# A change to a kernel

A Trainium2 kernel in raw Bass. Each change is traced through the code before it is run; then its result is given, and at the end why.

## The inputs

From the reference program:

~~~python
D_MODEL = 1024
BATCH = 1
SEQ = 1024
DEPTH = 1
DEC_BATCH = 8
DEC_SEQ = 8
PAST_LEN = 2048
PAGE_SIZE = 128
N_HEADS = 8
NOPE_DIM = 64
ROPE_DIM = 32
V_HEAD = 64
Q_LORA = 384
KV_LORA = 256
ATTN_WIDTH = N_HEADS * V_HEAD
CONV_CH = 512
CONV_K = 31
IN_WIDTH = Q_LORA + KV_LORA + ROPE_DIM + 2 * CONV_CH
MIX_WIDTH = ATTN_WIDTH + CONV_CH
D_FF = ((8 * D_MODEL // 3 + 255) // 256) * 256
PLE_DIM = 256
ROPE_THETA = 10000.0
Q_BLOCK = 128
EPS = 1e-6
NEG_INF = -1e30
SCALE = 1.0 / math.sqrt(NOPE_DIM + ROPE_DIM)
kernel_name = "hymba_conformer_mla_decoder_step"
F32 = jnp.float32
_drawn_inputs = setup_inputs
def setup_inputs(seed: int = 0) -> dict:
    key = jax.random.key(seed)
    ks = iter(jax.random.split(key, 48))
    def nrm(shape, scale=1.0):
        return jax.random.normal(next(ks), shape, F32) * scale
    def gain(n):
        return 1.0 + nrm((DEPTH, n), 0.05)
    n_pages = PAST_LEN // PAGE_SIZE
    n_used = DEC_BATCH * n_pages
    n_pool = n_used + n_used // 4
    page_table = jax.random.permutation(next(ks), n_pool)[:n_used].reshape(DEC_BATCH, n_pages).astype(jnp.int32)
    return {
        "x_prompt": nrm((BATCH, SEQ, D_MODEL)),
        "x_sample": nrm((DEC_BATCH, DEC_SEQ, D_MODEL)),
        "cache_ckv": nrm((DEPTH, n_pool, PAGE_SIZE, KV_LORA)),
        "cache_kpe": nrm((DEPTH, n_pool, PAGE_SIZE, ROPE_DIM)),
        "state_conv": nrm((DEPTH, DEC_BATCH, CONV_K - 1, CONV_CH), 0.5),
        "page_table": page_table,
        "p_prompt": nrm((DEPTH, BATCH, SEQ, PLE_DIM)),
        "p_sample": nrm((DEPTH, DEC_BATCH, DEC_SEQ, PLE_DIM)),
        "norm_mix": gain(D_MODEL),
        "w_in": nrm((DEPTH, D_MODEL, IN_WIDTH), D_MODEL ** -0.5),
        "q_lora_norm": gain(Q_LORA),
        "w_uq": nrm((DEPTH, Q_LORA, N_HEADS * (NOPE_DIM + ROPE_DIM)), Q_LORA ** -0.5),
        "kv_norm": gain(KV_LORA),
        "w_uk": nrm((DEPTH, KV_LORA, N_HEADS * NOPE_DIM), KV_LORA ** -0.5),
        "w_uv": nrm((DEPTH, KV_LORA, N_HEADS * V_HEAD), KV_LORA ** -0.5),
        "q_nope_norm": gain(NOPE_DIM),
        "k_nope_norm": gain(NOPE_DIM),
        "q_pe_norm": gain(ROPE_DIM),
        "k_pe_norm": gain(ROPE_DIM),
        "conv_w": nrm((DEPTH, CONV_K, CONV_CH), CONV_K ** -0.5),
        "conv_b": nrm((DEPTH, CONV_CH), 0.02),
        "conv_ln_g": gain(CONV_CH),
        "conv_ln_b": nrm((DEPTH, CONV_CH), 0.02),
        "norm_out_attn": gain(ATTN_WIDTH),
        "norm_out_conv": gain(CONV_CH),
        "w_out": nrm((DEPTH, MIX_WIDTH, D_MODEL), MIX_WIDTH ** -0.5),
        "norm_ffn": gain(D_MODEL),
        "w_gate": nrm((DEPTH, D_MODEL, D_FF), D_MODEL ** -0.5),
        "w_up": nrm((DEPTH, D_MODEL, D_FF), D_MODEL ** -0.5),
        "w_down": nrm((DEPTH, D_FF, D_MODEL), D_FF ** -0.5),
        "norm_ple": gain(D_MODEL),
        "w_ple_gate": nrm((DEPTH, D_MODEL, D_MODEL), D_MODEL ** -0.5),
        "w_ple_proj": nrm((DEPTH, PLE_DIM, D_MODEL), PLE_DIM ** -0.5),
    }
def setup_inputs(seed=0):
    import zlib
    import numpy as np
    out = dict(_drawn_inputs(seed))
    spreads = {}
    factors = {'q_pe_norm': 6.385,
     'conv_ln_b': 5.203,
     'norm_ple': 8.0,
     'q_nope_norm': 4.556,
     'k_nope_norm': 3.422}
    for name, (base, spread) in spreads.items():
        noise = np.random.default_rng([zlib.crc32(name.encode()), seed]).standard_normal(out[name].shape)
        drawn = base * np.exp(spread * noise) if base else spread * noise
        out[name] = __import__('jax').numpy.asarray(drawn.astype(out[name].dtype))
    for name, factor in factors.items():
        out[name] = (out[name] * factor).astype(out[name].dtype)
    return out
~~~

## The kernel

This version passes the check below. Parts that the changes do not touch are left out, as marked.

~~~python
from contextlib import ExitStack, contextmanager
import numpy as np
import concourse.bass as bass
from concourse import mybir
P = 128
DM = 1024
SEQ = 1024
NSEQ, TQ = 8, 8
NS = NSEQ * TQ
PAST, PAGE = 2048, 128
NPAGE = PAST // PAGE
NH, DN, DR, DV = 8, 64, 32, 64
# ... lines 13 to 15 left out
HIST = CK - 1
INW = QL + KL + DR + 2 * CC
DFF = 2816
PLE = 256
EPS = 1e-6
SCALE = 1.0 / float(np.sqrt(np.float32(DN + DR)))
NEG = -1e30
TILES = SEQ // P
NT = TILES + 1
NTOK = SEQ + NS
KC = DM // P
LC = KL // P
CCH = CC // P
HALF = 512
GROUPS = DFF // (2 * P)
KT = DFF // P // 2
DN_PRODUCTS = ["P1", "P6", "P7", "P5", "P4", "P3", "P2"]
DN_SAMPLE = {"P1": 0, "P2": 0, "P3": 1}
DN_STEPS = [step for p in DN_PRODUCTS for k in range(KT) for step in
            [(p, k)] + ([("B12", k)] if p == "P3" and k in (0, 2, 4, 6, 8) else []) + ([("B12", k + 1)] if p == "P3" and k == KT - 2 else [])]
DN_LEFT = {"P1": 0, "P2": 1, "P4": 2, "P5": 3, "P6": 4, "P7": 5, "P3": 6}
DN_RIGHT = {"P5": 0, "P7": 1, "P4": 2, "P6": 3}
DN_PLAIN = {"P1": (0, 0), "B12": (0, 1), "P2": (1, 0), "P3": (1, 1)}
DN_BANKS = {p: ((6, 7, 2, 5), (3, 4, 1, 0))[i % 2] for i, p in enumerate(DN_PRODUCTS)}
DN_S_BANK = {"P1": 0, "P3": 6, "P2": 3}
DN_ADDS = {"P1": [(0, 0), (0, 1), (1, 0), (1, 1)], "P6": [(0, 1), (1, 0), (1, 1)], "P7": [(1, 0), (1, 1)], "P5": [(0, 1), (1, 1)],
           "P4": [(1, 0)], "P3": [(0, 1)], "P2": [(0, 0)]}
DN_TILES = [(p, t) for p in DN_PRODUCTS for t in (["s"] if p in DN_SAMPLE else []) + list(range(4))]
DN_EVAC = {tile: i + 1 for i, tile in enumerate(DN_TILES)}
DN_DONE = {tile: i + 1 for i, tile in enumerate(tile for tile in DN_TILES if tile[1] != 3)}
DN_RING, DN_LEAD = 6, 3
STEPS = TILES * NH // 2
# ... lines 48 to 54 stand in the diff
PAIRS = DFF // P
TH = NTOK // 2
TC = TH // 2
KH = KC // 2
GATE_LOADS = 64
SUM_PARTS = {"a": (0, 224), "b": (224, 352), "c": (352, 480), "d": (480, TH)}
PARTS = {"A": (0, TC), "B": (TC, TH)}
PRODUCTS = ["P1", "P2", "P6", "P5", "P7", "P3", "P4"]
NP = len(PRODUCTS)
LEFT = {"P1": "A11", "P6": "S2", "P2": "A12", "P5": "S1", "P7": "S3", "P3": "S4", "P4": "A22"}
RIGHT = {"P1": "B11", "P6": "T2", "P2": "B21", "P5": "T1", "P7": "T3", "P3": "B22", "P4": "T4"}
PRODUCT_BANK = {"P1": 0, "P2": 2, "P6": 4, "P5": 6, "P7": 0, "P3": 2, "P4": 4}
FIRST_PRODUCTS = [(0, "P1"), (0, "P2"), (1, "P1"), (1, "P2"), (0, "P3"), (0, "P6"), (0, "P5"), (0, "P7"), (0, "P4"),
                  (1, "P6"), (1, "P5"), (1, "P7"), (1, "P3"), (1, "P4")]
FIRST_LEFT = [(0, "A11"), (0, "A12"), (0, "S2"), (1, "A11"), (1, "A12"), (0, "S4"), (0, "S1"), (0, "S3"), (0, "A22"),
              (1, "S2"), (1, "S1"), (1, "S3"), (1, "S4"), (1, "A22")]
FIRST_RESULTS = [(0, "C11"), (1, "C11"), (0, "U2"), (0, "V5"), (0, "C22"), (0, "U3"), (0, "C12"), (0, "C21"),
                 (1, "U2"), (1, "V5"), (1, "C22"), (1, "U3"), (1, "C12"), (1, "C21")]
RESULTS = ["C11", "U2", "V5", "C22", "U3", "C12", "C21"]
FIRST_SUMS = [(0, "S3"), (0, "S1"), (0, "S2"), (0, "S4"), (1, "S3"), (1, "S1"), (1, "S2"), (1, "S4")]
HIGH_B = ["B11A", "B11B", "B21A", "B21B", "B22A", "T2A", "B22B", "T2B", "T1A", "T1B", "T3A", "T3B", "T4A", "T4B"]
B_DVE = ["low B11A", "low B11B", "low B21A", "T1a", "T2a", "low B21B", "T1b", "T3a", "T2b", "T3b", "T4a",
         "T1c", "T2c", "T3c", "low B22A", "T1d", "T2d", "T3d", "low B22B", "T4b", "low T2A", "T4c", "T4d", "low T2B",
         "low T1A", "low T1B", "low T3A", "low T3B", "low T4A", "low T4B"]
LATW = QL + KL + DR
LAT = QL // P + LC
ZCOLS = ((0, QL), (QL, KL + DR))
GBLOCKS = [(0, 256), (256, 384), (640, 448)]
GTILES = [2, 5, NT]
UNITS = [(0, 0), (1, 0), (0, 1), (1, 1), (0, 2), (1, 2), (2, 0), (2, 1), (2, 2), (3, 0), (3, 1), (3, 2)]
NU = len(UNITS)
YQ = NSEQ // 4
QC = NH // 2 * TQ
CW = NH // 2 * DN + 2 * QC
# ... lines 89 to 106 left out
class Chain:
# ... lines 108 to 114 left out
    def loop(self, count, per):
        before = self.n
        with self.eng.Fori(0, count) as i:
# ... lines 118 to 120 left out
        self.base, self.n = 0, before + count * per
def build(nc, A, O):
    ctx = ExitStack()
    with ctx:
# ... lines 125 to 129 left out
        ident = sb("ident", [P, P])
# ... lines 131 to 301 left out
        kpeT = R.take(P)
# ... lines 303 to 317 left out
        cw_hi, cw_hi_r = R.take_split("cw_hi", LC, 2, CW)
        _, cw_lo_r = R.take_split("cw_lo", LC, 2, CW)
# ... lines 320 to 322 left out
        kpe = [R.take(NPAGE, DR), kpe1]
# ... lines 324 to 442 left out
        ps = ctx.enter_context(nc.psum_tensor("ps", [P, 8, 512], F32))
        S = {}
        def s_(name):
            if name not in S:
                S[name] = sem(name)
            return S[name]
# ... lines 449 to 463 left out
            return k + 1 + k // 2 + 1
        def long_count(k):
            return k + 1 + (k + 1) // 2
        def s_view(g, k):
            return ps[:, 2 * (k % 2):2 * (k % 2) + 2, :].rearrange("p a n -> p (a n)") if g else ps[:, 4, :]
        def prob_of(g, k):
            return prob[k % 2] if g else prob_s
        def nmax_of(g, k):
            _, _, i, hp = unit_of(g, k)
            return st(120 + 2 * i + hp)
        def sum_at(c, g, i=0, hp=0):
            return 136 + 16 * (c % 2) + 8 * g + 2 * (i % 4) + hp
        def pT_blocks(at, step, count):
            return arena[0:P, at:at + count * step].rearrange("p (j c) -> p j c", c=step)[:, :, 0:P]
        def pT0_at(c, hp):
            return cw_end + hp * PT0 if c == 0 else (lo_at if hp == 0 else 0)
        def pT_short(c, hp, i):
            return pT_blocks(pT0_at(c, hp) + i * P, 384, i + 1)
        def pT_wide(hp, i):
            return pT_blocks(pT_at[hp] + (i - 4) * P, 512, 4)
        def pT_long(hp, i):
            return pT_blocks(pT_at[hp] + 4 * 512 + (i - 4) * P, 384, i - 3)
        def pT_row(c, hp, g, j):
            at = pT0_at(c, hp) + j * 512 if g == 0 else pT_at[hp] + j * 512
            return arena[0:P, at:at + 512 - max(j - 4 * g, 0) * P]
        def W_HIGH(name):
            return 1 + W_ORDER.index(name)
        def W_COLS(b):
            return slice(QC, CW) if b % 2 == 0 else slice(0, CW - QC)
        def Q_COLS(b):
            return slice(CW - QC, CW) if b % 2 == 0 else slice(0, QC)
        def OUT_COLS(b):
# ... lines 496 to 501 stand in the diff
            return P if t < TILES else NS
        def nt_act(act, stage, n, src, rows, col, scratch):
            nc.scalar.activation(scratch[0:rows, :], src, ACT.Square,
                                 accum_out=st(col)[0:rows]).then_inc(s_(stage + "_sumsq"), 1)
        def nt_dve_mean(dve, stage, n, rows, col):
            dve.wait_ge(s_(stage + "_sumsq"), n)
            nc.vector.tensor_scalar(st(col + 1)[0:rows], st(col)[0:rows], 1.0 / DM, EPS, ALU.mult,
                                    ALU.add).then_inc(s_(stage + "_ms"), 1)
        def nt_dve_scale(dve, stage, n, src, rows, col, out):
            dve.wait_ge(s_(stage + "_rstd"), n)
            nc.vector.tensor_scalar(out[0:rows, :], src, st(col + 2)[0:rows], None,
                                    ALU.mult).then_inc(s_(stage + "_xn"), 1)
        def nt_pool(pool, stage, n, rows, col):
            pool.wait_ge(s_(stage + "_ms"), n)
            nc.gpsimd.tensor_tensor(st(col + 2)[0:rows], st(col + 1)[0:rows], mhalf[0:rows, 0:1],
                                    ALU.pow).then_inc(s_(stage + "_rstd"), 1)
        def nt_pe(pe, stage, n, rows, src, bank):
            pe.wait_ge(s_(stage + "_xn"), n)
            for k in range(KC):
                last = nc.tensor.transpose(ps[:, bank + k // 4, (k % 4) * P:(k % 4) * P + rows],
                                           src[0:rows, k * P:(k + 1) * P], ident[0:rows, 0:rows])
            last.then_inc(s_(stage + "_xT"), 1)
        def nt_dve_gain(dve, stage, n, rows, bank, gain, out):
            dve.wait_ge(s_(stage + "_xT"), n)
            g0 = COLS[gain][0] if isinstance(gain, str) else gain
            for b in range(2):
                src = ps[:, bank + b, :].rearrange("p (k c) -> p k c", c=P)[:, :, 0:rows]
                g = gcol[:, g0 + 4 * b:g0 + 4 * b + 4].unsqueeze(2).to_broadcast([P, 4, rows])
                last = nc.vector.tensor_tensor(out[:, 4 * b:4 * b + 4, :], src, g, ALU.mult)
            last.then_inc(s_(stage + "_hT"), 1)
        OUT = (2, 6)
# ... lines 533 to 561 left out
        def a_high(name, s):
            return nc.scalar.activation(A_hi[name][1], A_from[s][name], ACT.Copy)
# ... lines 564 to 577 left out
        def _(sp):
# ... lines 579 to 634 left out
            def load_kpe(b, s):
                for g in range(NPAGE):
                    sp.dma_start(kpe[s][:, g, :], A["cache_kpe"][0, bass.ds(page_of(b, g), 1)].rearrange("a p n -> (a p) n"))\
# ... lines 638 to 651 left out
            for b in range(2, NSEQ):
                sp.wait_ge(s_("kpT_done"), 4 * (b - 1))
# ... lines 654 to 656 left out
            sp.wait_ge(s_("kpT_done"), 4 * (NSEQ - 1))
# ... lines 658 to 799 left out
        def _(pool):
            ch = Chain(pool, s_("pool_own"))
            ch.link(nc.gpsimd.memset(ident[:, :], 0.0))
            nc.gpsimd.affine_select(out=ident[:, :], in_=ident[:, :], compare_op=ALU.not_equal, fill=1.0,
# ... lines 804 to 821 left out
            def power(out, ms, count):
                return nc.gpsimd.tensor_tensor(out, ms, mhalf[0:ms.shape[0], 0:count], ALU.pow)
# ... lines 824 to 893 left out
            nc.gpsimd.tensor_copy(ident_r, ident[:, :]).then_inc(s_("self_place"), 1)
# ... lines 895 to 920 left out
            nc.gpsimd.tensor_tensor(cw_lo_r[:, :, :, QC:CW - QC], w_uk[:, :, :].rearrange("p k (a n) -> p k a n", a=2), cw_hi[:, :, :, QC:CW - QC], ALU.subtract)
# ... lines 922 to 926 left out
            nc.gpsimd.tensor_tensor(ident2, ident[:, 0:NS], ident[:, NS:2 * NS], ALU.add).then_inc(s_("self_place"), 1)
# ... lines 928 to 996 left out
        def _(act):
# ... lines 998 to 1005 left out
            def high_x(t):
# ... lines 1007 to 1009 left out
                nc.scalar.activation(hA_hi_r[:, :, t * P:t * P + r], src, ACT.Copy).then_inc(s_("act_high"), 1)
            def high_gw(c, u=slice(0, 2)):
# ... lines 1012 to 1016 left out
                nc.scalar.activation(gw_hi_r[c % 2][:, :, u, :], gw_raw[c % 2][:, :, u, :], ACT.Copy).then_inc(s_("w_high"), 1)
# ... lines 1018 to 1023 left out
            def high_wl(i):
                act.wait_ge(s_("wl_loaded"), 16)
                k = slice(2 * i, 2 * i + 2)
                nc.scalar.activation(wl_hi_r[:, k, :], wl_raw[:, k, :], ACT.Copy).then_inc(s_("w_high"), 1)
            act.wait_ge(s_("pool_consts"), 1)
            nc.scalar.activation(unit_out[:, 0:1], ident[0:1, 0:1], ACT.Sigmoid)
# ... lines 1030 to 1065 left out
            for a in range(2):
                last = nc.scalar.activation(glu_s[:, :, 4 * a:4 * a + 4, 0:HIST],
                                            ps[:, a, 0:CCH * 120].rearrange("p (c b n) -> p c b n", b=4, n=HIST), ACT.Copy)
# ... lines 1069 to 1089 left out
            def high_c(i):
                t, r = SEQ_TILES[i], rows_of(SEQ_TILES[i])
                act.wait_ge(s_("tokens_turned"), NT + i + 1)
                for b, k0, k1 in ((0, 0, QL // P), (1, QL // P, LAT)):
                    src = ps[:, CT_BANK + b, 0:(k1 - k0) * P].rearrange("p (k c) -> p k c", c=P)[:, :, 0:r]
                    last = nc.scalar.activation(cT_hi_r[:, k0:k1, t * P:t * P + r], src, ACT.Copy)
                last.then_inc(s_("act_high"), 1)
            def high_kv(hi, w):
                for k in range(LC):
                    last = nc.scalar.activation(hi[k], w[:, k, :], ACT.Copy)
# ... lines 1100 to 1102 left out
            nc.scalar.activation(glu_s[:, :, :, HIST:HIST + TQ], glu_new.rearrange("p c (b q) -> p c b q", q=TQ), ACT.Copy)\
                .then_inc(s_("hist_ready"), 1)
            act.wait_ge(s_("side_turned"), 3)
            nc.scalar.activation(gout[0:HIST, 0, :], ps[0:HIST, GOUT_BANK, :], ACT.Copy)
            nc.scalar.activation(gout[0:NS, 1, :], ps[0:NS, GOUT_BANK + 1, :], ACT.Copy).then_inc(s_("gout_ready"), 1)
            for t in range(1, NT):
# ... lines 1109 to 1115 left out
                if t == 3:
                    act.wait_ge(s_("wq_loaded"), 16)
                    nc.scalar.activation(wq_hi_r, wq_raw, ACT.Copy).then_inc(s_("w_high"), 1)
# ... lines 1119 to 1128 left out
            def copy_qk(i):
# ... lines 1130 to 1132 left out
                nc.scalar.activation(qh[0:r, :, :].rearrange("p (a h) d -> p a (h d)", a=2), ps[0:r, Q_BANK:Q_BANK + 2, 0:QL],
                                     ACT.Copy).then_inc(s_("qk_copied"), 1)
# ... lines 1135 to 1138 left out
                nc.scalar.activation(kh[0:r, :, 0:DN], ps[0:r, K_BANK, :].rearrange("p (h d) -> p h d", d=DN),
                                     ACT.Copy).then_inc(s_("qk_copied"), 1)
            def kT_copy(i):
# ... lines 1142 to 1145 left out
                nc.scalar.activation(dst, src, ACT.Copy).then_inc(s_("kT_ready"), 1)
            for i in range(NT):
# ... lines 1148 to 1152 left out
                if i >= 1:
                    act.wait_ge(s_("qkv_done"), QKV(i, 3))
                    nc.scalar.activation(V[:, SEQ_TILES[i], :], ps[:, V_BANK, :], ACT.Copy).then_inc(s_("v_ready"), 1)
                    kT_copy(i - 1)
            act.wait_ge(s_("abs_done"), 1)
            nc.scalar.activation(w_ukT, ps[0:DN, 2:6, :].rearrange("p a (h c) -> p (a h) c", c=KL), ACT.Copy).then_inc(s_("abs_ready"), 1)
            kT_copy(NT - 1)
            nc.scalar.activation(unit_out[:, 1:2], ident[0:1, 0:1], ACT.Exp)
            act.wait_ge(s_("qT_ready"), NT)
            def high_qk(c, p):
# ... lines 1163 to 1168 left out
                nc.scalar.activation(v[0:DQ, :], raw.rearrange("p t n -> p (t n)"), ACT.Copy).then_inc(s_("qk_high"), 1)
# ... lines 1170 to 1177 left out
            def out_copy(n):
                act.wait_ge(s_("out_done"), 4 * (n // 2) + (1, 3)[n % 2])
                nc.scalar.activation(oT, ps[:, 7 - n % 2, :], ACT.Copy).then_inc(s_("oT_ready"), 1)
            def long_copy(k):
                _, _, i, hp = unit_of(1, k)
                act.wait_ge(s_("pt_done"), turned(1, k))
                nc.scalar.activation(pT_long(hp, i), ps[:, 6, 0:(i - 3) * P].rearrange("p (j c) -> p j c", c=P), ACT.Copy).then_inc(s_("ptB_ready"), 1)
            def short_act(k):
                c, _, i, hp = unit_of(0, k)
                act.wait_ge(s_("pt_done"), turned(0, k))
                nc.scalar.activation(pT_short(c, hp, i), ps[:, 7, 0:(i + 1) * P].rearrange("p (j c) -> p j c", c=P), ACT.Copy).then_inc(s_("ptB_ready"), 1)
# ... lines 1189 to 1198 left out
            nc.scalar.activation(q_abs, ps[:, 5:5 + LC, :].rearrange("p a (h n) -> p a h n", h=NH), ACT.Copy).then_inc(s_("abs_ready"), 1)
# ... lines 1200 to 1205 left out
                    expo(0, k + 1)
                if k % 2 == 1:
                    short_act(k)
                if k + 2 < STEPS:
                    expo(1, k + 2)
                if k < 6:
                    high_qk(1, k)
            long_copy(STEPS - 1)
            pair_out(NH // 2 - 1)
            nc.scalar.activation(cw_hi_r[:, :, :, QC:CW - QC], w_uk[:, :, :].rearrange("p k (a n) -> p k a n", a=2), ACT.Copy).then_inc(s_("w_high"), 1)
            def high_q(b):
                out = cw_hi_r[:, :, :, Q_COLS(b)].rearrange("p k a (h q) -> p (k a) h q", q=TQ)
                nc.scalar.activation(out, q_abs[:, :, :, b * TQ:(b + 1) * TQ].rearrange("p k (a h) q -> p (k a) h q", a=2), ACT.Copy).then_inc(s_("w_high"), 1)
            high_q(0)
            high_q(1)
            def soft_exp(b, s):
                act.wait_ge(s_("s_shift"), b + 1)
                nc.scalar.activation(p_tok, s_tok[s], ACT.Exp).then_inc(s_("ptok_ready"), 1)
            def high_pair(p):
                act.wait_ge(s_("ctr_done"), p + 1)
                if p >= 2:
                    act.wait_ge(s_("k_done"), 2 * p - 2)
                nc.scalar.activation(pT_hi_r[p % 2], ps[:, PT_BANK + p % 2, :].rearrange("p (a c) -> p a c", c=P), ACT.Copy).then_inc(s_("ctr_ready"), 1)
            def page_square(b, g):
                n, (kc, qc) = NPAGE * b + g, OUT_COLS(b)
                bank = K0 + 2 * (n % 2)
                act.wait_ge(s_("k_done"), n + 1)
                if n >= 2:
                    act.wait_ge(s_("ksum_done"), n - 1)
                if b >= 1:
                    act.wait_ge(s_("sc_used"), 4 * (b - 1) + g // 4 + 1)
                nc.scalar.activation(ksq[n % 2].rearrange("p (a n) -> p a n", a=2), ps[:, bank:bank + 2, kc], ACT.Square)
# ... lines 1238 to 1244 stand in the diff
                    act.wait_ge(s_("pv_s_done"), NSEQ - 1)
                if k == 5:
                    act.wait_ge(s_("k_done"), NPAGE * NSEQ)
                nc.scalar.activation(wo_hi_r[k], w_out[:, k, :], ACT.Copy, scale=gcol[:, COLS["norm_out_attn"][0] + k:COLS["norm_out_attn"][0] + k + 1])\
                    .then_inc(s_("w_high"), 1)
            def high_m(i, half):
                r = rows_of(OUT_TILES[i])
                if half == 0:
                    act.wait_ge(s_("m_xT"), i + 1)
                if half == 1 and i >= 1:
                    act.wait_ge(s_("c_wout_done"), i)
                k = slice(4 * half, 4 * half + 4)
                nc.scalar.activation(m_hi_r[:, k, 0:r], ps[:, M_BANK(i) + half, :].rearrange("p (k c) -> p k c", c=P)[:, :, 0:r], ACT.Copy)\
                    .then_inc(s_("m_high"), 1)
            def centred_square(i):
                t, r = OUT_TILES[i], rows_of(OUT_TILES[i])
                act.wait_ge(s_("centred"), i + 1)
                if i >= 1:
                    act.wait_ge(s_("mix_sumsq"), i)
                nc.scalar.activation(c_scr[i][0:r, :], conv_n[0:r, :], ACT.Square, accum_out=st(24)[0:r]).then_inc(s_("var_sumsq"), 1)
                act.wait_ge(s_("var_sumsq"), i + 1)
                ch.link(nc.scalar.activation(c_scr[i][0:r, :], attn_tok[0:r, t, :], ACT.Square, accum_out=st(16)[0:r]))
            def x2_square(i):
                t, r = OUT_TILES[i], rows_of(OUT_TILES[i])
                act.wait_ge(s_("x2_ready"), i + 1)
                if i >= 1:
                    act.wait_ge(s_("c_xT"), i)
                nt_act(act, "c", i + 1, x2[0:r, t, :], r, 0, xn2)
            def conv_silu(i):
                r = rows_of(OUT_TILES[i])
                act.wait_ge(s_("ln_ready"), i + 1)
                ch.link(nc.scalar.activation(conv_n[0:r, :], conv_n[0:r, :], ACT.Silu))
                nc.scalar.activation(c_scr[i][0:r, :], conv_n[0:r, :], ACT.Square,
                                     accum_out=st(17)[0:r]).then_inc(s_("mix_sumsq"), 1)
            def high_b(name):
                what, part = name[0:-1], name[-1]
                nc.scalar.activation(b_cols(B_hi[what][1], part), b_cols(B_full[what], part), ACT.Copy).then_inc(s_("b_high"), 1)
            def high_a(name, s):
                a_high(name, s).then_inc(s_("a_high"), 1)
            def seq_act(b, s):
                for g in range(NPAGE):
# ... lines 1286 to 1289 left out
                    if b == 0 and g in (0, 1):
                        act.wait_ge(s_("self_place"), 4)
                        for j in (2 * g, 2 * g + 1):
                            last = nc.scalar.activation(q_bd[j * DR:(j + 1) * DR, :, j, :].rearrange("p b (h q) -> p b h q", q=TQ),
                                                        qT_s[DN:DQ, :, :].rearrange("p h (b q) -> p b h q", q=TQ), ACT.Copy)
# ... lines 1295 to 1309 left out
            def chunk_copy(c):
                act.wait_ge(s_("yT_done"), c + 1 if c == 0 else c + 2)
                nc.scalar.activation(conv_tok[:, 0:TILES, c * P:(c + 1) * P],
                                     ps[:, 2:4, :].rearrange("p a (k c) -> p (a k) c", c=P), ACT.Copy).then_inc(s_("yT_ready"), 1)
# ... lines 1314 to 1316 left out
            nc.scalar.activation(conv_tok[0:NS, TILES, :], ps[0:NS, O_BANK, :], ACT.Copy).then_inc(s_("yT_ready"), 1)
# ... lines 1318 to 1322 left out
            nc.scalar.activation(unit_out[:, 2:3], ident[0:1, 0:1], ACT.Exp)
# ... lines 1324 to 1329 left out
            for j in range(1, NT):
                high_m(j, 0)
                if j == 1:
                    high_m(j, 1)
                    act.wait_ge(s_("pv_s_done"), NSEQ + 1)
                    nc.scalar.activation(attn_tok[0:NS, TILES, :], ps[0:NS, 4, :], ACT.Copy).then_inc(s_("s_done"), 1)
# ... lines 1336 to 1360 left out
            def copy_p1(s, bank):
                nc.scalar.activation(two(U2[s]), bank_pair(bank), ACT.Copy).then_inc(s_("p1_copied"), 1)
# ... lines 1363 to 1462 left out
            def high_step(i):
                s, n = i % DN_RING, i // DN_RING + 1
                act.wait_ge(s_(f"slot_loaded{s}"), SLOT_PAGES[s] + 32 * n)
                nc.scalar.activation(dn_hi[s][1], dn_raw[s], ACT.Copy).then_inc(s_("a_high"), 1)
# ... lines 1467 to 1471 left out
            def high_pg(i, k):
                act.wait_ge(s_(f"w_pg_loaded{i}"), (96, 64)[i])
                nc.scalar.activation(w_pg_hi_r[i][:, k:k + 2, :], w_pg[i][:, k:k + 2, :], ACT.Copy).then_inc(s_("w_high"), 1)
# ... lines 1475 to 1480 left out
            def high_p(j):
                r = rows_of(PLE_TILES[j])
                act.wait_ge(s_("ppT_done"), j + 1)
                nc.scalar.activation(p_hi_r[:, :, 0:r], ps[:, PP_BANK[j], 0:2 * P].rearrange("p (k c) -> p k c", c=P)[:, :, 0:r], ACT.Copy).then_inc(s_("m_high"), 1)
            for i in range(DN_LEAD, len(DN_STEPS)):
# ... lines 1486 to 1488 left out
                if i == dn_first("P5") + 9:
                    nc.scalar.activation(w_pp_hi_r, w_pp, ACT.Copy).then_inc(s_("w_high"), 1)
# ... lines 1491 to 1510 left out
        def _(dve):
# ... lines 1512 to 1537 left out
            def taps(count):
                for _ in range(count):
                    c, k = next(tap_list, (None, None))
                    if c is None:
                        return
                    if k == 0:
                        if c >= 1:
                            dve.wait_ge(s_("y_ready_c"), c)
                        dve.wait_ge(s_("glu_ready"), 1 + max(j for j, (cc, _) in enumerate(UNITS) if cc <= c))
                        ins = nc.vector.tensor_scalar(y_of(c), glu[:, c, 0:SEQ], tapw[:, c, 0:1], gcol[:, c + COLS["conv_b"][0]:c + COLS["conv_b"][0] + 1],
                                                      ALU.mult, ALU.add)
                    else:
                        ins = nc.vector.scalar_tensor_tensor(y_of(c), glu[:, c, k:k + SEQ], tapw[:, c, k:k + 1], y_of(c), ALU.mult, ALU.add)
                    if k == CK - 1:
                        ins.then_inc(s_("y_ready_c"), 1)
                    else:
                        ch.link(ins)
# ... lines 1555 to 1591 left out
            taps(1)
            low_gw(2, "gw2")
            glu_mult(5)
            taps(3)
            glu_mult(6)
            low_gw(3, "gw3")
            taps(3)
            glu_mult(7)
            taps(6)
            glu_mult(8)
            taps(6)
            glu_mult(9)
            taps(4)
            glu_mult(10)
            taps(6)
# ... lines 1607 to 1646 left out
            taps(2)
            latents(0)
            taps(2)
            for i in range(1, NT):
# ... lines 1651 to 1656 left out
                if i < NT - 1:
                    taps(2)
# ... lines 1659 to 1741 left out
            for k in range(STEPS):
# ... lines 1743 to 1745 left out
                if first:
                    taps(4)
# ... lines 1748 to 1757 left out
            taps(4)
            out_rows(NH - 2)
            out_rows(NH - 1)
            def max_three(b, s):
                dve.wait_ge(s_("sc_used"), 4 * b + 3)
# ... lines 1763 to 1788 left out
            def quad(b, s, q):
# ... lines 1790 to 1793 left out
                nc.vector.tensor_tensor(s_tok[s][:, 4 * q:4 * q + 4, :], s_part.rearrange("p g h q -> p g (h q)"),
                                        ps[:, PE_BANK, 0:4 * NS].rearrange("p (g n) -> p g n", n=NS), ALU.add).then_inc(s_("sc_used"), 1)
            def last_quad(b, s):
# ... lines 1797 to 1799 left out
                dve.wait_ge(s_("sc_used"), 4 * b + 4)
                col_max(b, s)
            def low_pair(p):
                dve.wait_ge(s_("ctr_ready"), p + 1)
                nc.vector.tensor_tensor(pT_lo_r[p % 2], ps[:, PT_BANK + p % 2, :].rearrange("p (a c) -> p a c", c=P), pT_hi[p % 2], ALU.subtract).then_inc(s_("clo_ready"), 1)
# ... lines 1805 to 1815 left out
            def centre(i):
                t, r = OUT_TILES[i], slice(0, rows_of(OUT_TILES[i]))
                if i == 0:
                    dve.wait_ge(s_("yT_ready"), 1 + CCH)
                    dve.wait_ge(s_("kpT_done"), 4 * (NSEQ - 1))
# ... lines 1821 to 1846 left out
                nc.vector.tensor_scalar(mixn[r, CC:2 * CC], conv_n[r, :], st(23)[r], None, ALU.mult).then_inc(s_("m_xn"), 1)
# ... lines 1848 to 1877 left out
                low_a(FIRST_A(n, name), name, n)
            def sum_b(name):
                b_sum(nc.vector, name).then_inc(s_("b_dve"), 1)
            def low_b(name):
                dve.wait_ge(s_("b_high"), 1 + HIGH_B.index(name))
                b_low(nc.vector, name).then_inc(s_("b_dve"), 1)
            def summed(name):
                dve.wait_ge(s_("b_dve"), 1 + B_DVE.index(name))
            def seq_dve(b, s, prev):
                for g in range(NPAGE):
                    q = g // 4
                    if g % 2 == 0 and (NPAGE * b + g) // 2 + 1 < NPAGE * NSEQ // 2:
                        low_pair((NPAGE * b + g) // 2 + 1)
                    if g == 15:
                        quad(b, s, 2)
                        if b == NSEQ - 1:
                            mix_scale(0)
                    dve.wait_ge(s_("ksq_ready"), NPAGE * b + g + 1)
                    nc.vector.reduce_sum(ms_k[:, g, :], ksq[g % 2].rearrange("p (h d) -> p h d", d=DN), AXX)\
                        .then_inc(s_("ksum_done"), 1)
                    if g % 4 == 3:
                        dve.wait_ge(s_("ksum_done"), NPAGE * b + g + 1)
                        nc.vector.tensor_scalar(ms_k[:, 4 * q:4 * q + 4, :], ms_k[:, 4 * q:4 * q + 4, :], 1.0 / DN, EPS,
                                                ALU.mult, ALU.add).then_inc(s_("msk_ready"), 1)
                    if g in (7, 11):
                        quad(b, s, q - 1)
                    if prev and g == 2:
                        max_three(b - 1, 1 - s)
                    if prev and g == 3:
                        last_quad(b - 1, 1 - s)
                    if prev and g == 5:
# ... lines 1909 to 1916 stand in the diff
                        if g == 9:
                            centre(0)
                        if g == 10:
                            variance(0)
                        if g == 11:
                            layer_norm(0)
                        if g == 13:
                            mix_stat(0)
                    if prev and g == 12:
                        out_lat(b - 1, 1 - s)
                    if b >= 2 and g == 0:
                        out_latT(b - 2, s)
            low_pair(0)
            for b in range(NSEQ):
                seq_dve(b, b % 2, b > 0)
            out_latT(NSEQ - 2, 0)
            max_three(NSEQ - 1, 1)
            low_m(0, 0)
            low_m(0, 1)
            centre(1)
            low_wo(5)
            variance(1)
            last_quad(NSEQ - 1, 1)
            row_of_max(NSEQ - 1, 1)
            shift(NSEQ - 1, 1)
            layer_norm(1)
            mix_stat(1)
            out_lat(NSEQ - 1, 1)
            mix_scale(1)
            out_latT(NSEQ - 1, 1)
            for j in range(1, NT):
# ... lines 1948 to 2199 left out
            def gated(j, h, count):
                t, s = PLE_TILES[j], j % 2
                r, w = slice(0, rows_of(t)), slice(h[0] * HALF, h[-1] * HALF + HALF)
                dve.wait_ge(s_("pp_done"), count)
# ... lines 2204 to 2279 left out
        def _(pe):
            ch = Chain(pe, None)
            mm, tr = nc.tensor.matmul, nc.tensor.transpose
# ... lines 2283 to 2290 left out
            def fill(bank, left, right, count):
                for _ in range(count):
                    mm(ps[:, bank, 0:right.shape[-1]], left, right, start=True, stop=True)
            def fill_kv(bank, count):
                fill(bank, wk_hi_r[0][:, 0:P], wk_hi_r[0], count)
            def turn_x(t):
# ... lines 2297 to 2300 left out
                for k in range(KC):
                    last = tr(ps[:, X_BANK[t] + k // 4, (k % 4) * P:(k % 4) * P + r], x_in[t % 4][0:r, k * P:(k + 1) * P], ident[0:r, 0:r])
# ... lines 2303 to 2319 left out
            fill(7, ident[:, :], ident[:, :], 11)
            turn_x(0)
            turn_x(1)
            fill(7, ident[:, :], ident[:, :], 9)
            pe.wait_ge(s_("consts"), 16 * (len(COLS) + 1))
            tr(ps[:, CONST_BANK, 0:NCOL], gain_rows, ident[0:NCOL, 0:NCOL])
            for c in range(CCH):
                last = tr(ps[:, CONST_BANK, 32 + c * CK:32 + (c + 1) * CK], tap_rows[:, c * P:(c + 1) * P], ident[0:CK, 0:CK])
# ... lines 2328 to 2346 left out
            for a in range(2):
                for c in range(CCH):
                    last = tr(ps[:, a, c * 120:(c + 1) * 120], hist[a][0:120, c * P:(c + 1) * P], ident[0:120, 0:120])
# ... lines 2350 to 2367 left out
            def turn_c(i):
# ... lines 2369 to 2374 left out
                for k in range(LAT):
                    src = cqn[0:r, k * P:(k + 1) * P] if k < 3 else ckvn[0:r, (k - 3) * P:(k - 2) * P]
                    last = tr(ps[:, CT_BANK + k // 3, (k % 3) * P:(k % 3) * P + r], src, ident[0:r, 0:r])
# ... lines 2378 to 2380 left out
            for c in range(CCH):
                tr(ps[0:HIST, GOUT_BANK, c * P:(c + 1) * P], glu[:, c, SEQ:SEQ + HIST], ident[:, :])
            for c in range(CCH):
                last = tr(ps[0:NS, GOUT_BANK + 1, c * P:(c + 1) * P], glu_new[:, c, :], ident[:, :])
# ... lines 2385 to 2410 left out
            def turn_qk(i):
# ... lines 2412 to 2419 left out
                for h in range(NH):
                    last = tr(ps[0:DQ, QT_BANK + h // 4, (h % 4) * P:(h % 4) * P + r], qh[0:r, h, :], ident[0:r, 0:r])
# ... lines 2422 to 2430 left out
                for h in range(NH):
                    last = tr(ps[0:DQ, KT_BANK + h // 4, (h % 4) * P:(h % 4) * P + r], kh[0:r, h, :], ident[0:r, 0:r])
# ... lines 2433 to 2455 left out
            for h in range(NH):
                for k in range(LC):
                    last = tr(ps[0:DN, 2 + h // 2, (h % 2) * KL + k * P:(h % 2) * KL + (k + 1) * P], w_uk[:, k, h * DN:(h + 1) * DN], ident[:, :])
# ... lines 2459 to 2488 left out
            def wide_T(k):
# ... lines 2490 to 2496 left out
                for j in range(i + 1):
                    last = tr(ps[:, 5 + j // 4, (j % 4) * P:(j % 4 + 1) * P], prob_of(1, k)[:, j * P:(j + 1) * P], ident[:, :])
# ... lines 2499 to 2501 left out
            def short_T(k):
# ... lines 2503 to 2508 left out
                for j in range(i + 1):
                    last = tr(ps[:, 7, j * P:(j + 1) * P], prob_of(0, k)[:, j * P:(j + 1) * P], ident[:, :])
# ... lines 2511 to 2525 left out
            def out_T(n):
# ... lines 2527 to 2529 left out
                for k in range(4):
                    last = tr(ps[:, 7, k * P:(k + 1) * P], oT[:, k * P:(k + 1) * P], ident[:, :])
# ... lines 2532 to 2545 left out
            scores(1, 1)
            scores(0, 0)
            for h in range(NH):
                for k in range(LC):
                    last = mm(ps[:, 5 + k, h * NS:(h + 1) * NS], w_ukT[:, h, k * P:(k + 1) * P], qT_s[0:DN, h, :], start=True, stop=True)
            last.then_inc(s_("abs_done"), 1)
            for k in range(STEPS):
                if k + 1 < STEPS:
                    scores(0, k + 1)
                if k + 2 < STEPS:
                    scores(1, k + 2)
                if k >= 1 and k % TILES == 0:
                    out_T(2 * (k // TILES) - 1)
                if k == 0:
                    pe.wait_ge(s_("abs_ready"), 2)
                if k % TILES == 0:
                    wide_T(k)
                    short_T(k)
                else:
                    short_T(k)
                    wide_T(k)
                if k % TILES == TILES - 1:
                    pair_end(k // TILES)
            def pair_T(p):
                b, g = 2 * p // NPAGE, 2 * p % NPAGE
                s = b % 2
                if g in PART_PAGES:
                    part = PART_PAGES.index(g)
                    pe.wait_ge(s_(f"slot_loaded{3 * s + part}"), PART_LOADS[part] * (b // 2 + 1) + (16 if part == 2 else 0))
                if p >= 2:
                    pe.wait_ge(s_("clo_ready"), p - 1)
                for j in range(2):
# ... lines 2578 to 2583 stand in the diff
                    pe.wait_ge(s_("w_low_pool"), 5 + b + 1)
                if n == 0:
                    pe.wait_ge(s_("o_evac"), NH)
                if n == 1:
                    pe.wait_ge(s_("yT_ready"), 2)
# ... lines 2589 to 2605 stand in the diff
                mm(ps[:, PE_BANK, 0:4 * NS], kpeT, q_bd[:, b, :, :].rearrange("p g n -> p (g n)"), start=True, stop=True).then_inc(s_("sc_done"), 1)
            def m_T(i):
                r = rows_of(OUT_TILES[i])
                if i >= 1:
                    pe.wait_ge(s_("m_hT"), 2 * i)
                else:
                    pe.wait_ge(s_("clo_ready"), NPAGE * NSEQ // 2)
                nt_pe(pe, "m", i + 1, r, mixn, M_BANK(i))
            def h_T(i):
                if i >= 1:
                    pe.wait_ge(s_("c_hT"), i)
                else:
                    pe.wait_ge(s_("s_done"), 1)
                nt_pe(pe, "c", i + 1, rows_of(OUT_TILES[i]), xn2, 4)
            def wout(i, ks):
                r = rows_of(OUT_TILES[i])
                if ks[0] == 0 and i >= 2:
                    pe.wait_ge(s_("x2_ready"), i - 1)
                for k in ks:
                    if k % 4 == 0:
                        pe.wait_ge(s_("m_hT"), 2 * i + k // 4 + 1)
                    if i == 0 and k in (0, 5):
                        pe.wait_ge(s_("w_low_dve"), 7 + KC - (1 if k < 5 else 0))
                    for h in range(2):
                        if r == NS:
                            last = pair_mm(ps[:, OUT[i % 2] + h, :], m_hi_r[:, k, :], (wo_hi_r[k][:, h * HALF:(h + 1) * HALF], wo_lo_r[:, k, h * HALF:(h + 1) * HALF]),
                                           start=(k == 0), stop=(k == KC - 1))
                            continue
                        last = split_mm(ps[0:r, OUT[i % 2] + h, :], (m_hi_r[:, k, 0:r], m_lo_r[:, k, 0:r]),
                                        (wo_hi_r[k][:, h * HALF:(h + 1) * HALF], wo_lo_r[:, k, h * HALF:(h + 1) * HALF]), start=(k == 0), stop=(k == KC - 1))
                if i == NT - 1 and ks[-1] == 3:
                    last.then_inc(s_("c_wout_half"), 1)
                if ks[-1] == KC - 1:
                    last.then_inc(s_("c_wout_done"), 1)
            def seq_pe(b, s):
                for g in range(NPAGE):
                    n = NPAGE * b + g
# ... lines 2643 to 2650 stand in the diff
                        pe.wait_ge(s_("yT_ready"), CHUNK_AFTER.index(b - 1) + 3)
                    if b and g == 5:
                        max_T(b - 1)
                    if b and g == 6:
                        max_B(b - 1)
                    if b and g == 9:
                        pv(b - 1, 1 - s)
                    if b and g == 15:
                        lat_T(b - 1)
            def chunk_T(b, c):
                if b >= 0:
                    pe.wait_ge(s_("ksq_ready"), NPAGE * b + NPAGE)
                pe.wait_ge(s_("y_ready_c"), c + 1)
                for t in range(TILES):
                    last = tr(ps[:, 2 + t // 4, (t % 4) * P:(t % 4 + 1) * P], y_of(c)[:, t * P:(t + 1) * P], ident[:, :])
                last.then_inc(s_("yT_done"), 1)
            def max_T(b):
                pe.wait_ge(s_("mpart_ready"), b + 1)
                mm(ps[0:NS, O_BANK, 0:P], m_part, ident[:, :], start=True, stop=True).then_inc(s_("max_done"), 1)
            def max_B(b):
                pe.wait_ge(s_("mrow_ready"), b + 1)
                mm(ps[:, O_BANK, P:P + NS], m_row[0:NS, :], ident[0:NS, 0:NS], start=True, stop=True).then_inc(s_("max_done"), 1)
            def pv(b, s):
                pe.wait_ge(s_("ptok_ready"), b + 1)
                for g in range(NPAGE + 1):
                    h = slice(NS * (g % 2), NS * (g % 2) + NS)
                    last = mm(ps[h, O_BANK, 0:KL + 1], p_tok[:, g, :], pages[s][:, g, :], start=(g < 2), stop=(g >= NPAGE - 1))
                last.then_inc(s_("pv_s_done"), 1)
            def lat_T(b):
                pe.wait_ge(s_("olat_ready"), b + 1)
                for k in range(LC):
                    last = mm(ps[:, O_BANK, k * NS:(k + 1) * NS], o_lat[:, k * P:(k + 1) * P], ident2, start=True, stop=True)
                last.then_inc(s_("olT_done"), 1)
            pair_T(0)
            out_T(NH - 1)
            chunk_T(-1, 0)
            pe.wait_ge(s_("ys_summed"), 4 * CCH)
            pe.wait_ge(s_("o_evac"), NH)
            for c in range(CCH):
                last = tr(ps[0:NS, O_BANK, c * P:(c + 1) * P], y_s[:, c, :, :].rearrange("p b q -> p (b q)"), ident[:, :])
            last.then_inc(s_("yT_done"), 1)
            for b in range(NSEQ):
                seq_pe(b, b % 2)
                if b in CHUNK_AFTER:
                    chunk_T(b, 1 + CHUNK_AFTER.index(b))
            kpe_T(NSEQ - 1, 3)
            m_T(0)
            kpe_scores(NSEQ - 1, 3)
            pe.wait_ge(s_("ksq_ready"), NPAGE * NSEQ)
            wout(0, range(0, 5))
            max_T(NSEQ - 1)
            wout(0, range(5, 6))
            max_B(NSEQ - 1)
            wout(0, range(6, KC))
            pv(NSEQ - 1, 1)
            lat_T(NSEQ - 1)
            m_T(1)
            pe.wait_ge(s_("olT_ready"), NSEQ)
            for h in range(NH):
                for k in range(LC):
                    last = mm(ps[0:NS, 4, h * DV:(h + 1) * DV], oT_lat[:, k, h, :, :].rearrange("p b q -> p (b q)"),
                              w_uv[:, k, h * DV:(h + 1) * DV], start=(k == 0), stop=(k == LC - 1))
            last.then_inc(s_("pv_s_done"), 1)
            for i in range(1, NT):
                wout(i, range(0, 4))
                if i < NT - 1:
                    m_T(i + 1)
                wout(i, range(4, KC))
                h_T(i - 1)
            def product_half(name, bank, c):
                a, b, w = LEFT[name], RIGHT[name], slice(c * TC, (c + 1) * TC)
                for k in range(KH):
                    last = split_mm(ps[:, bank + c, 0:TC], (A_hi[a][1][:, k, :], A_lo[a][:, k, :]), (B_hi[b][1][:, k, w], B_lo[b][:, k, w]),
                                    start=k == 0, stop=k == KH - 1)
                return last
            def first(n, name, bank):
                b = RIGHT[name]
                pe.wait_ge(s_("a_split"), FIRST_A(n, LEFT[name]))
                for c, part in enumerate("AB"):
                    low = "low " + b + part
# ... lines 2731 to 2783 left out
            def p_T(j):
                r = rows_of(PLE_TILES[j])
                pe.wait_ge(s_(f"p_loaded{j % 2}"), 16 * (j // 2 + 1))
                for k in range(PLE // P):
                    last = tr(ps[:, PP_BANK[j], k * P:k * P + r], p_in[j % 2][0:r, k * P:(k + 1) * P], ident[0:r, 0:r])
# ... lines 2789 to 2913 left out
~~~

## The check

Each version is built for the chip and then run in the instruction-level simulator with its race detector on. The run must end, and the outputs must be finite and agree with the reference within bounds. A version can fail by a data race, a semaphore race, a deadlock, NaN or inf, wrong values, a read of memory that it has not written, or a refusal by the build. The simulator fills memory that was never written with NaN and refuses most reads of bytes that still belong to an earlier tile.

## Change 1, to the kernel above

~~~diff
--- before.py
+++ after.py
@@ -48,7 +48,8 @@
 SPLITS = [(0, -1), (0, 1), (1, -1), (1, 1), (0, 0), (1, 0)]
 SPLIT_FOR = {(1, 0): 2, (0, 0): 5, (1, 1): 4, (0, 1): 6}
 PART_PAGES = (0, 4, 8)
-TAP_PAGES = (0, 1, 2, 4, 6, 8, 9, 10, 14)
+FIRST_TAP_PAGES = (0, 1, 2, 4, 6, 8, 9, 10, 14)
+TAP_PAGES = (4, 6, 8, 9, 9, 9, 10, 13, 14)
 PART_LOADS = (4 * 16, (4 + NPAGE) * 16, 8 * 16)
 HT = 64
 NHT = NTOK // HT
@@ -496,6 +497,9 @@
             n, q = NH // 2 * DN, QC
             return (slice(0, n), slice(n, n + q)) if b % 2 == 0 else (slice(q, n + q), slice(0, q))
         K0, PT_BANK, PE_BANK, O_BANK = 0, 4, 6, 7
+        KPE_AT = CW - QC
+        def KPE_BANK(b, q):
+            return K0 + 3 if 4 * b + q < 4 * NSEQ - 1 else PT_BANK
         def QKV(i, n):
             return n if i == 0 else 3 * i - 1 + n
         def rows_of(t):
@@ -1238,7 +1242,7 @@
                 nc.scalar.activation(s_raw[:, g, :].rearrange("p (a n) -> p a n", a=2), ps[:, bank:bank + 2, qc], ACT.Copy).then_inc(s_("ksq_ready"), 1)
             def kpe_copy(b, q):
                 act.wait_ge(s_("kpT_done"), 4 * b + q + 1)
-                nc.scalar.activation(kpeT, ps[:, PE_BANK, 4 * NS:4 * NS + P], ACT.Copy).then_inc(s_("kpT_ready"), 1)
+                nc.scalar.activation(kpeT, ps[:, KPE_BANK(b, q), KPE_AT:KPE_AT + P], ACT.Copy).then_inc(s_("kpT_ready"), 1)
             def high_wo(k):
                 act.wait_ge(s_("out_proj_loaded"), 16)
                 if k == 4:
@@ -1909,8 +1913,7 @@
                         row_of_max(b - 1, 1 - s)
                     if prev and g == 6:
                         shift(b - 1, 1 - s)
-                    if g in TAP_PAGES:
-                        taps(1)
+                    taps((TAP_PAGES if prev else FIRST_TAP_PAGES).count(g))
                     if b == NSEQ - 1:
                         if g in WO_PAGE.values():
                             low_wo([k for k in WO_PAGE if WO_PAGE[k] == g][0])
@@ -2578,6 +2581,9 @@
                     for k in range(LC):
                         last = tr(ps[:, PT_BANK + p % 2, (j * LC + k) * P:(j * LC + k + 1) * P], pages[s][:, g + j, k * P:(k + 1) * P], ident[:, :])
                 last.then_inc(s_("ctr_done"), 1)
+            def kpe_T(b, q):
+                out = ps[:, KPE_BANK(b, q), KPE_AT:KPE_AT + P]
+                tr(out, kpe[b % 2][:, 4 * q:4 * q + 4, :].rearrange("p g r -> p (g r)"), ident[:, :]).then_inc(s_("kpT_done"), 1)
             def page_K(b, g):
                 n = NPAGE * b + g
                 if g == 0:
@@ -2589,17 +2595,17 @@
                 pe.wait_ge(s_("clo_ready"), n // 2 + 1)
                 if n >= 2:
                     pe.wait_ge(s_("ksq_ready"), n - 1)
+                if g % 4 == 1 and n >= 4:
+                    kpe_T(b if g > 1 else b - 1, g // 4 - 1 if g > 1 else 3)
                 for a in range(2):
                     for k in range(LC):
                         c, w = n % 2 * LC + k, W_COLS(b)
                         last = split_mm(ps[:, K0 + 2 * (n % 2) + a, 0:CW - QC], (pT_hi_r[n // 2 % 2][:, c, :], pT_lo_r[n // 2 % 2][:, c, :]),
                                         (cw_hi_r[:, k, a, w], cw_lo_r[:, k, a, w]), start=(k == 0), stop=(k == LC - 1))
                 last.then_inc(s_("k_done"), 1)
-            def kpe_T(b, q):
+            def kpe_scores(b, q):
                 if 4 * b + q >= 1:
                     pe.wait_ge(s_("sc_used"), 4 * b + q)
-                tr(ps[:, PE_BANK, 4 * NS:4 * NS + P], kpe[b % 2][:, 4 * q:4 * q + 4, :].rearrange("p g r -> p (g r)"), ident[:, :]).then_inc(s_("kpT_done"), 1)
-            def kpe_scores(b, q):
                 if b == 0 and q == 0:
                     pe.wait_ge(s_("abs_ready"), 4)
                 pe.wait_ge(s_("kpT_ready"), 4 * b + q + 1)
@@ -2643,8 +2649,6 @@
                     if g % 2 == 0 and n // 2 + 1 < NPAGE * NSEQ // 2:
                         pair_T(n // 2 + 1)
                     page_K(b, g)
-                    if g % 4 == 1 and n >= 4:
-                        kpe_T(b if g > 1 else b - 1, g // 4 - 1 if g > 1 else 3)
                     if g % 4 == 2 and n >= 4:
                         kpe_scores(b if g > 2 else b - 1, g // 4 - 1 if g > 2 else 3)
                     if g == 0 and b - 1 in CHUNK_AFTER:
~~~

### Trace

1. Hunks in order.
 - Constants: `FIRST_TAP_PAGES` keeps the old list, and `TAP_PAGES` gets a new list with repeats.
 - Helpers: `KPE_AT = CW - QC`, and `KPE_BANK` gives bank `K0 + 3`, or `PT_BANK` for the last quad.
 - ACT `kpe_copy`: reads `ps` at the new bank and column.
 - DVE `seq_dve`: `taps(count)` replaces the membership test.
 - PE `kpe_T`: writes the new place and loses the `sc_used` wait.
 - PE `page_K`: calls `kpe_T` before its matmuls when `g % 4 == 1 and n >= 4`.
 - PE `kpe_scores`: takes over the `sc_used` wait.
 - PE `seq_pe`: the old call after `page_K` goes away.

2. Numbers. `QC` = 4·8 = 32, `CW` = 4·64 + 64 = 320, `KPE_AT` = 288. The transposed key block takes columns 288 to 415 of a 512-column bank, which fits. `page_K` writes columns 0 to 287 of banks `K0 + 2 * (n % 2) + a`, so odd n uses banks 2 and 3. `kpe_T` in the loop runs at g = 1, 5, 9, 13, always odd n, so it shares bank 3 with that same page. The columns are disjoint.

3. Do the `start` matmuls of the page destroy the transposed block? The Trainium skill's PSUM page states that `first_mm` clears the has_written bits of the whole bank on the written quadrants and not the data. Columns 288 onward are not written by the page, and nothing accumulates onto them. Their data survives.

4. Does `kpe_T` in bank 3 meet an ACT reader? Take b=0, g=5, n=5. It follows `pe.wait_ge(s_("ksq_ready"), n - 1)`, value 4, which the copy into `s_raw` of page 3 raises. Page 3 is the last user of banks 2 and 3, and its Square precedes that copy on ACT. The bank is free.

5. Does ACT read bank 3 while PE writes page n into it? The place of `kpe_copy` in `seq_act` lies in lines that are left out. If it follows `page_square(b, g)`, the wait there, `k_done >= n + 1`, has drained page n. The next writer of bank 3 is page n+2 (g=7). Before it PE runs `kpe_scores` at g=6, which waits `kpT_ready >= 4 * b + q + 1`, so the copy is over by then. The tail of the copy is ordered. Its head depends on the unseen position, so nothing is claimed from it.

6. Was the `sc_used` wait in `kpe_T` protecting `kpeT`? The copy (0,1) overwrites `kpeT` after `kpT_done` 2. The transpose that raises it follows `kpe_scores(0,0)` on PE, and the skill's TensorE page has matmuls start and complete in program order. The read of `kpeT` by the scores is therefore over. The wait for the writes to `PE_BANK` columns 0 to 255 now stands in `kpe_scores`, before its matmul: for (0,1) `sc_used >= 1`, for (7,3) `sc_used >= 31`. Nothing is lost.

7. Loading of `kpe`: `pair_T` at g=4, called in iteration 2, waits `PART_LOADS[1]` = 320, that is 4 pages plus 16 key blocks. The first `kpe_T` is in iteration 5. The refill waits `kpT_done >= 4 * (b - 1)`, for b=2 value 4, which is raised by `kpe_T(0, 3)`. The counts are unchanged.

8. Taps: the new list has 9 entries (4, 6, 8, 9, 9, 9, 10, 13, 14), like the old one. b=0 uses `FIRST_TAP_PAGES`. The number per sequence is unchanged and the order within the tap list also; only the interleaving with DVE work moves, and chained links stay in `taps`.

9. Last quad. `KPE_BANK(7, 3)`: 4·7 + 3 = 31 is not below 31, so it is `PT_BANK` = 4, columns 288 to 415. Is bank 4 free? Pair 62 used it. `page_K(7, 15)` waited `clo_ready >= 127 // 2 + 1` = 64, so the ACT and DVE reads of pairs 62 and 63 are done. The write itself is safe.

10. What writes bank 4 next? After the loop PE issues `kpe_T(NSEQ - 1, 3)`, then `m_T(0)`, then `kpe_scores(NSEQ - 1, 3)`. `m_T(0)` is `nt_pe(pe, "m", 1, r, mixn, M_BANK(0))`, which writes column blocks k%4 of 128 in two banks, including 256 to 383 and 384 onward. `M_BANK` is defined in left-out lines, so its value has to be bounded from its uses. It takes i, so it is not meant to be one constant.
 - Later tiles: `OUT = (2, 6)` takes banks 2, 3, 6, 7, and `h_T` takes 4 and 5. That leaves 0 and 1.
 - Tile 1: the `w_uv` product goes to bank 4 straight after `m_T(1)`, before `low_m(1, ...)` can have read, so tile 1 is also at 0.
 - Tile 0: then it is the one that differs. Banks 2 and 3 receive `wout(0)` and still hold page 127, and 6 and 7 hold `PE_BANK` and `O_BANK`. Banks 4 and 5 remain.
 - The guard for i = 0, `clo_ready >= NPAGE * NSEQ // 2`, is exactly the release of the `PT_BANK` pair.

11. Is `kpe_copy(7, 3)` ordered before `m_T(0)`? The waits of `m_T(0)` are `clo_ready` 64, already met in step 9, and `m_xn` 1. `m_xn` comes from `mix_scale(0)`, issued by DVE at g=15 of the last sequence, before its wait for `ksq_ready` 128. Neither includes `kpT_ready`. The only PE wait for `kpT_ready` 32 is in `kpe_scores(7, 3)`, one call too late. So ACT reads bank 4 columns 288 to 415 while PE may overwrite the same bytes, in the same bank and quadrants. In the earlier version the block sat in bank 6, which `m_T(0)` does not touch.

12. Weighing. The ordinary quads in bank 3 are closed on the write side and by `kpe_scores` on the tail. The fault met is the last quad: nothing orders its PSUM read on ACT with the following transposes on PE. Wrong scores would also result from the overwrite, but the unordered access is reported first. The remaining doubt is the unseen `M_BANK`. The forecast is a data race.

Verdict before the run: it fails with a data race (chance of passing: 17 in 100).

### Result

The version failed with a data race.

~~~text
PsumBankConflict: PSUM bank conflict (core 0): PE WRITE(ps) and the earlier Activation READ(ps) both use PSUM bank 4, partitions 0-31, and nothing orders them: the earlier instruction is Activation instruction #687 and engine PE is only synchronized with Activation instructions through #684.
Prior Instruction I-6408 : ACT Activation wait:S[kpT_done]>=32 out=[dt.float32@arena_set+36536:[[50560, 128], [1, 128]]] in=[dt.float32@ps_set+2336:[[4096, 128], [1, 128]], 0, 1, 0] func=ActivationFunctionType.Copy  update:S[kpT_ready]++1
Current Instruction I-15427 :  PE Matmult wait:S[m_xn]>=1 out=[dt.float32@ps_set+2048:[[4096, 128], [1, 128]]] in=[dt.float32@ident_set:[[128, 128], [1, 128]], dt.float32@arena_set+44920:[[50560, 128], [1, 128]]] start_tensor_calc=True stop_tensor_calc=True is_transpose=True tile_size=(128, 128) tile_position=(0, 0) 
~~~

## Trying a fix

Step 11 found this fault: Activation #687, waiting `kpT_done` 32, reads `ps_set+2336`, bank 4 column 288; I-15427, waiting `m_xn` 1, writes bank 4, with PE synchronized only through #684. `m_T(0)` needs `kpT_ready` 32 before its first transpose; `KPE_BANK` can stay.

~~~diff
--- before.py
+++ after.py
@@ -2617,4 +2617,5 @@
                 else:
                     pe.wait_ge(s_("clo_ready"), NPAGE * NSEQ // 2)
+                    pe.wait_ge(s_("kpT_ready"), 4 * NSEQ)
                 nt_pe(pe, "m", i + 1, r, mixn, M_BANK(i))
             def h_T(i):
~~~

`kpT_ready` reaches 32 only when the copy of quad (7, 3) completes, so all transposes of `m_T(0)` follow its read of bank 4. The copy needs `kpT_done` 32, raised before `m_T(0)`, and the message lists it as the earlier access, so a deadlock is unlikely. The ordinary quads ran before this point. `quad(7, 1, 2)` precedes `mix_scale(0)`, so the moved `sc_used` wait exposes nothing there. A later hidden fault remains possible. Chance of passing: 92 in 100.

The patched version passed the check.

The run confirms that the added wait orders the copy of quad (7, 3) before `m_T(0)`, and that it brings no deadlock; the patched version was not run on a chip. It cures the fault and keeps the change whole. It gives up the overlap of that copy with the first transposes. Calling `m_T(0)` after `kpe_scores(NSEQ - 1, 3)` would be another place, since that call already waits for `kpT_ready` 32.

## Why change 1 failed

The simulator's rule is per bank and partitions: a PE write and an Activation read of one PSUM bank need an order even at disjoint columns. Before the change the block sat in `PE_BANK`, which `m_T(0)` leaves alone. A chip would be harmed whenever the two overlap: the Trainium skill's PSUM page reports `PSUM_COLLISION` and wrong reads for a TensorE write against a ScalarE read in one bank and quadrant.

The trace in hindsight. The forecast was right. Step 11 decided it, after step 10 had inferred from bank uses that tile 0 lands in bank 4; `M_BANK` is left out and the message settles it, its write starting at 2048 = 4·512. "The only PE wait for `kpT_ready` 32" holds for the printed lines, and the message's synchronization count agrees.

Recounted and holding: 288 to 415, `clo_ready` 64, `PART_LOADS[1]` = 320, 9 taps, `sc_used` 31.

Step 5 left the head of the bank 3 copy open; the patched version keeps bank 3 for quads 0 to 30 and passed.

To carry over. When a transposed block moves to another PSUM bank, check that each access by another engine to that bank and its quadrants, disjoint columns included, is ordered before or after the copy that reads the block, by a wait of its own or through other waits. Give the last trip with its own bank a separate check against the code after the loop.
